# A change to a kernel

A Trainium2 kernel in raw Bass. Each change is traced through the code before it is run; then its result is given, and at the end why.

## The inputs

From the reference program:

~~~python
D_MODEL = 1024
BATCH = 1
SEQ = 512
DEPTH = 1
CHUNK = 64
Q_BLOCK = 128
A_HEADS = 8
A_HEAD_DIM = 64
A_WIDTH = A_HEADS * A_HEAD_DIM
B_HEADS = 8
B_Q_RANK = 256
B_KV_RANK = 128
B_NOPE = 64
B_ROPE = 32
B_V_DIM = 64
B_WIDTH = B_HEADS * B_V_DIM
ROPE_BASE = 10000.0
FFN_HIDDEN = 2816
NORM_EPS = 1e-6
NEG_INF = -1e30
IN_SIZES = (A_WIDTH, A_WIDTH, A_WIDTH, A_HEADS, B_Q_RANK, B_KV_RANK, B_ROPE, D_MODEL, D_MODEL)
IN_WIDTH = 3 * A_WIDTH + A_HEADS + B_Q_RANK + B_KV_RANK + B_ROPE + 2 * D_MODEL
NSA_HEADS = 16
NSA_KV_GROUPS = 2
NSA_HEADS_PER_GROUP = NSA_HEADS // NSA_KV_GROUPS
NSA_HEAD_DIM = 64
CMP_BLOCK = 32
CMP_STRIDE = 16
CMP_HIDDEN = 256
SLC_BLOCK = 64
SLC_TOPN = 16
WINDOW = 512
ROPE_THETA = 500000.0
ROPE_DIM = NSA_HEAD_DIM // 4
FORCED_SCORE = 1.0e4
RET_HEADS = 8
RET_KEY_DIM = 64
RET_VAL_DIM = 128
RET_CHUNK = 128
RET_ROPE_THETA = 10000.0
D_FF = 2816
EPS = 1e-6
GN_EPS = 1e-5
NEG_INF_2 = -1e30
NSA_Q_W = NSA_HEADS * NSA_HEAD_DIM
D_IN = sum(IN_WIDTHS)
def setup_inputs(seed=0):
    out = dict(first_inputs(seed))
    for name, value in second_inputs(seed + 1).items():
        if name != "x":
            out[name + "_2"] = value
    return out
def setup_inputs(seed=0):
    import zlib
    import numpy as np
    out = dict(_drawn_inputs(seed))
    spreads = {}
    factors = {'q_a_norm_g': 8.0,
     'kv_a_norm_g': 6.924,
     'b_gate': 8.0,
     'ffn1_norm_2': 5.867,
     'mix_norm_2': 4.389,
     'cmp_pos_emb_2': 52.201,
     'ret_gn_gain_2': 23.613,
     'ffn2_norm_2': 20.52,
     'final_norm_2': 22.416}
    for name, (base, spread) in spreads.items():
        noise = np.random.default_rng([zlib.crc32(name.encode()), seed]).standard_normal(out[name].shape)
        drawn = base * np.exp(spread * noise) if base else spread * noise
        out[name] = __import__('jax').numpy.asarray(drawn.astype(out[name].dtype))
    for name, factor in factors.items():
        out[name] = (out[name] * factor).astype(out[name].dtype)
    return out
~~~

## The kernel

This version passes the check below. Parts that the changes do not touch are left out, as marked.

~~~python
from contextlib import ExitStack
import numpy as np
import concourse.bass as bass
from concourse import mybir
P = 128
D = 1024
S = 512
KT = D // P
TB = S // P
FF = 2816
FT = FF // P
RING = 4
LOOKAHEAD = 2
CW = KT * P
# ... lines 15 to 20 left out
AX = mybir.AxisListType
# ... lines 22 to 43 left out
COLS = {}
# ... lines 45 to 52 left out
def build_program(nc, stream, xt, cols, tables, rows, decays, pos, w2, out):
    top = ExitStack()
    with top:
        origin = -(-nc.sbuf_base // 32) * 32
        top.enter_context(nc.sbuf_tensor("arena", [P, (nc.sbuf_top - nc.sbuf_base) // 4 - 16], F32))
        def sb(name, shape, dt, at):
            assert origin + at + 4 * int(np.prod(shape[1:])) <= nc.sbuf_usable_end, name
            return nc.alloc_sbuf_tensor_at(name, shape, dt, offset=origin + at)
        def sem(name):
            return top.enter_context(nc.semaphore(name))
        K = 1024
# ... lines 64 to 79 left out
        A0 = 101 * K
# ... lines 81 to 84 left out
        H = S // 2
        HT = KT // 2
# ... lines 87 to 99 left out
        banks = [top.enter_context(nc.psum_tensor(f"bank{b}", [P, S], F32)) for b in range(8)]
# ... lines 101 to 132 left out
        def mm3(to, a_hi, a_lo, b_hi, b_lo, start=True, stop=True):
# ... lines 134 to 136 left out
        def mm2(to, both, first, second, start=True, stop=True):
            nc.tensor.matmul(to, both, first, start=start, stop=False, skip_group_check=True)
            return nc.tensor.matmul(to, both, second, start=False, stop=stop, skip_group_check=True)
        def tile_chunk(slot, to, b_hi, b_lo, at=0, tiles=KT, normed=None):
# ... lines 141 to 204 left out
        def feed_forward(name, factor, gain, source_done, banks_free, joint=None, closing=None, opened=None):
# ... lines 206 to 241 left out
            def pe_part(pe):
# ... lines 243 to 285 left out
                lower, upper, left, right = slice(0, HT), slice(HT, KT), slice(0, H), slice(H, S)
# ... lines 287 to 367 left out
            def act_part(act):
                if joint:
                    act.wait_ge(gains_made, 4)
                for k in range(KT):
                    act.wait_ge(source_done[0], source_done[1] + k)
                    nc.scalar.activation(xn_hi[:, k, :], x[:, k, :], ACT.Identity,
                                         scale=col[:, gain + k:gain + k + 1]).then_inc(m["hi"], 1)
                ahead(high_part, act, first_in, 0)
                for k in range(KT):
# ... lines 377 to 381 left out
                    nc.scalar.activation(squares[:, k % 4, :], x[:, k, :], ACT.Square,
                                         scale=col[:, weight:weight + 1] if joint else 1.0).then_inc(m["squared"], 1)
                ahead(high_part, act, first_in, 2)
                ahead(high_part, act, first_in, 3)
                for k in range(KT):
                    nc.scalar.activation(scaled_x[:, k, :], x[:, k, :], ACT.Identity,
                                         scale=col[:, gain + k:gain + k + 1]).then_inc(c["gate"], 1)
                act.wait_ge(m["summed"], nb["summed"] + 1)
                nc.scalar.activation(norm_r[:], banks[7][:], ACT.Sqrt,
                                     bias=col[:, COLS["eps2" if joint else "eps"]:COLS["eps2" if joint else "eps"] + 1],
                                     scale=1.0 / D).then_inc(m["root"], 1)
# ... lines 393 to 438 left out
                if joint:
                    act.wait_ge(f["summed"], 1)
                    nc.scalar.activation(fin_r[:], banks[7][:], ACT.Sqrt, bias=col[:, COLS["eps"]:COLS["eps"] + 1],
                                         scale=1.0 / D).then_inc(f["root"], 1)
# ... lines 443 to 447 left out
                if lb:
                    eps = col[:, COLS["eps"]:COLS["eps"] + 1]
                    nc.scalar.activation(small[:, 0:1], eps, ACT.Sqrt)
                    for k in range(KT):
# ... lines 452 to 455 left out
                        if opened:
                            nc.scalar.activation(xg_hi[:, k, :], x[:, k, :], ACT.Identity,
                                                 scale=col[:, opened + k:opened + k + 1]).then_inc(m["hi"], 1)
# ... lines 459 to 469 left out
            def dve_part(dve):
# ... lines 471 to 493 left out
                def joined(to, bank, n):
                    nc.vector.tensor_tensor(to, banks[bank][:, 0:H], snaps[:, n], ALU.add).then_inc(c["gated"], 1)
                for t in range(2 * FIRST_BODY):
                    first, second = ((0, 1), (2, 3), (4, 5), (6, 7), (0, 1), (2, 3))[t]
                    to = h[:, t * S:(t + 1) * S]
# ... lines 499 to 645 left out
        def link(eng, s):
            count = [0]
            def step(instruction):
                instruction.then_inc(s, 1)
                count[0] += 1
                eng.wait_ge(s, count[0])
# ... lines 652 to 666 left out
        def scores_rows(qb):
            return slice(OFF[qb], OFF[qb + 1])
        SCORE_ORDER = (0, 2, 1, 3)
        def score_bank(qb):
            return (banks[0][:, 0:P], banks[1][:, 0:2 * P], banks[0][:, P:S], banks[2][:])[qb]
        def at_least(eng, s, n, base=0):
            if n > 0:
                eng.wait_ge(s, n + base)
# ... lines 675 to 687 left out
        c_hi = sb("c_hi", [P, 3, S], F32R, A0 + 40 * K)
        c_lo = sb("c_lo", [P, 3, S], F32R, A0 + 46 * K)
# ... lines 690 to 708 left out
        def attention(q_raw, k_raw, v_raw, y_tile, scale, latent, fg):
# ... lines 710 to 798 left out
            def joined(dve, h):
                dve.wait_ge(s["half"], h + 1 + z["half"])
                r, to = halves(h % 2)[0], h // 2 + y_tile
                apart(dve)
                nc.vector.tensor_tensor(y1[r, to, :], y1[r, to, :], banks[6 + h % 2][r, :], ALU.add).then_inc(s["out"], 1)
# ... lines 804 to 828 left out
            def biased(dve, h):
                for place_of, qb in enumerate(SCORE_ORDER):
# ... lines 831 to 835 left out
                    width = (qb + 1) * P
# ... lines 837 to 882 left out
        def mixer1():
# ... lines 884 to 1019 left out
            def act_part(act):
                for k in range(KT):
# ... lines 1022 to 1025 left out
                    nc.scalar.activation(xn_hi[:, k, :], x[:, k, :], ACT.Identity,
                                         scale=col[:, COLS["mix1"] + k:COLS["mix1"] + k + 1]).then_inc(m["hi"], 1)
# ... lines 1028 to 1037 left out
                nc.scalar.activation(norm_r[:], banks[7][:], ACT.Sqrt, bias=col[:, COLS["eps"]:COLS["eps"] + 1],
                                     scale=1.0 / D).then_inc(m["root"], 1)
# ... lines 1040 to 1064 left out
                for n, width in enumerate((256, 128)):
                    act.wait_ge(m["summed"], b["summed"] + n + 1)
                    nc.scalar.activation(c_r[:, n, :], banks[1 + n][:], ACT.Sqrt, bias=col[:, COLS["eps"]:COLS["eps"] + 1],
                                         scale=1.0 / width).then_inc(m["root"], 1)
# ... lines 1069 to 1118 left out
            def dve_part(dve):
                c = [0]
                def step(instruction):
                    instruction.then_inc(a["rope"], 1)
                    c[0] += 1
                    dve.wait_ge(a["rope"], c[0])
# ... lines 1125 to 1298 left out
        def merged_out(pe, s, c0, fo, m_hi, m_lo, first_gated=0):
            slots = [ready(pe, fo, j) for j in range(2)]
            at_least(pe, s["gated"], first_gated, c0["gated"] + 4)
# ... lines 1302 to 1316 left out
        def merge_one():
# ... lines 1318 to 1370 left out
            def dve_part(dve):
# ... lines 1372 to 1381 left out
                for j in range(KT):
                    ahead(low_part, dve, fo, j)
                    finished(dve, fo, j)
                    nc.vector.tensor_tensor(x[:, j, :], x[:, j, :], banks[j % 4][:], ALU.add).then_inc(s["x"], 1)
            def pool_part(pool):
# ... lines 1387 to 1391 left out
                for T in range(KT):
                    pool.wait_ge(s["gated"], 2 * (T + 1) + 4 + c0["gated"])
                    nc.gpsimd.tensor_tensor(m1_temp(T, 0), m1_temp(T, 0), m1_temp(T, 1), ALU.add).then_inc(s["sum"], 1)
# ... lines 1395 to 1401 left out
        cmp_c = sb("cmp_c", [P, 64], F32, A0 + 8 * K)
        cmp_s = sb("cmp_s", [P, 64], F32, A0 + 8 * K + 256)
# ... lines 1404 to 1411 stand in the diff
        kc_sw = sb("kc_sw", [P, 64], F32, A0 + 14 * K + 256)
        hidden_k = sb("hidden_k", [P, 2, 64], F32, A0 + 15 * K)
        hidden_v = sb("hidden_v", [P, 2, 2, P], F32, A0 + 16 * K)
        a_raw = sb("a_raw", [P, KT, S], F32, A0 + 16 * K)
        nqk = sb("nqk", [P, 12, S], F32, A0 + 32 * K)
        nv = sb("nv", [P, TB, 256], F32, A0 + 56 * K)
# ... lines 1418 to 1432 stand in the diff
        csc = sb("csc", [P, 2, TB, 32], F32, A0 + 100 * K)
        cpad = sb("cpad", [P, 2, TB * (P + 32)], F32, A0 + 101 * K)
        cpt_hi = sb("cpt_hi", [P, S], F32R, 90 * K)
        cpt_lo = sb("cpt_lo", [P, S], F32R, 94 * K)
        c_top, c_total, c_inverse, nguard = (small[:, 32 + 8 * n:40 + 8 * n] for n in range(4))
# ... lines 1438 to 1446 left out
        rv_lo = sb("rv_lo", [P, 2, 2, S], F32R, A0 + 88 * K)
# ... lines 1448 to 1463 left out
        rv_hi_d, rv_lo_d = spill("rv_hi", F32), spill("rv_lo", F32)
# ... lines 1465 to 1473 left out
        def mixer2(n_mix2, x_done, last_sum, recip_done, opened):
            n_act, n_dve, n_pool, n_hi, n_lo = n_mix2
            norm_done = (n_lo[0], n_lo[1] + KT)
            t = {k: sem(f"b2_{k}") for k in ("tables", "v", "gate", "gate_t", "gates", "blk", "hi", "lo", "hid",
                                             "gelu", "kv", "kc", "pad", "pre")}
            k_twice = sem("b2_k_twice")
            def tables_in(pool):
# ... lines 1481 to 1483 left out
                for tile in (nsa_c, nsa_s, ret_c, ret_s, cmp_c, cmp_s, cmp_add, cmp_keep):
                    n = int(np.prod(tile.shape[1:]))
                    to = tile[:].rearrange("p a b -> p (a b)") if len(tile.shape) == 3 else tile[:]
                    pool.dma_start(to, rows[:, at:at + n]).then_inc(t["tables"], 16)
# ... lines 1488 to 1499 left out
                            pe.wait_ge(norm_sems["hi"], opened["hi"] + k + 1)
# ... lines 1501 to 1530 left out
            def place_of(n):
# ... lines 1532 to 1537 left out
            def pe_part(pe):
# ... lines 1539 to 1563 left out
                def compressed_v():
                    pe.wait_ge(t["gelu"], 4)
                    pe.wait_ge(t["kc"], 4)
# ... lines 1567 to 1611 left out
            def act_part(act):
# ... lines 1613 to 1632 left out
                for c in range(8):
# ... lines 1634 to 1636 left out
                    if c == 7:
                        act.wait_ge(t["kc"], 4)
# ... lines 1639 to 1657 left out
                act.wait_ge(t["kc"], 5)
                high_vc(0)
            def dve_part(dve):
# ... lines 1661 to 1663 left out
                def blocks(kv, heads=range(2)):
                    for g in heads:
                        for half in range(2):
                            r = slice(64 * half, 64 * half + 64)
                            view = ck[r, 2 * kv + (g != half), :].rearrange("p (n k two) -> p two k n", k=8, two=2)[:, half]
                            for a in range(2):
                                at = COLS["pos"] + 8 * a
                                emb = col[r, at:at + 8].rearrange("p (k o) -> p k o", o=1).to_broadcast([64, 8, 31])
                                nc.vector.tensor_tensor(blk[r, kv, 8 * a:8 * a + 8, 32 * g:32 * g + 31],
                                                        view[:, :, a:a + 31], emb, ALU.add).then_inc(t["blk"], 1)
# ... lines 1674 to 1681 left out
                nc.vector.tensor_tensor(fold, ident[:, 0:64], ident[:, 64:P], ALU.add)
                for n in range(10):
# ... lines 1684 to 1693 left out
                    finished(dve, *place_of(n))
# ... lines 1695 to 1705 left out
                    if n == 0:
                        dve.wait_ge(t["gate_t"], 1)
                        nc.vector.tensor_copy(gates[:], banks[6][:, 0:192].rearrange("p (t h) -> p t h", t=TB)
                                              ).then_inc(t["gates"], 1)
# ... lines 1710 to 1713 left out
                    if n == 6:
                        dve.wait_ge(t["kv"], 1)
                        nc.vector.stream_shuffle(kc_sw[:], banks[6][:, 128:192], SWAP8).then_inc(t["kc"], 1)
                        nc.vector.tensor_tensor(kc_raw[:], banks[6][:, 128:192], cmp_c[:], ALU.mult).then_inc(t["kc"], 1)
                        dve.wait_ge(t["kc"], 1)
                        nc.vector.tensor_tensor(kc_sw[:], kc_sw[:], cmp_s[:], ALU.mult).then_inc(t["kc"], 1)
                        dve.wait_ge(t["kc"], 3)
                        nc.vector.tensor_tensor(kc_raw[:], kc_raw[:], kc_sw[:], ALU.add).then_inc(t["kc"], 1)
                ahead(low_part, dve, fk, 1)
                dve.wait_ge(t["kv"], 3)
                nc.vector.tensor_copy(vc_raw[:], banks[6][:, 192:448].rearrange("p (g d) -> p g d", g=2)
                                      ).then_inc(t["kc"], 1)
            def pool_part(pool):
                def blocks_low(kv):
                    pool.wait_ge(t["hi"], kv + 1)
                    nc.gpsimd.tensor_tensor(blk_parts[:, kv, :, 1, :], blk[:, kv], blk_parts[:, kv, :, 0, :],
                                            ALU.subtract).then_inc(t["lo"], 1)
                blocks_low(0)
                for n in range(10):
# ... lines 1733 to 1739 left out
                    if n >= 2:
                        nc.gpsimd.tensor_tensor(nqk[:, n - 2, :], nqk[:, n - 2, :], swapped[:, n % 2, :],
                                                ALU.add).then_inc(q["done"], 1)
                    else:
                        for g in range(2):
                            r, tile = slice(64 * g, 64 * g + 64), 2 * n + 8 + g
                            nc.gpsimd.tensor_tensor(nqk[r, tile, :], nqk[r, tile, :], swapped[r, n % 2, :],
                                                    ALU.add).then_inc(q["done"], 1)
# ... lines 1748 to 1751 left out
                    if n == 2:
                        nc.gpsimd.memset(cpad[:], 0.0).then_inc(t["pad"], 1)
# ... lines 1754 to 1761 left out
                low_vc(pool, 0)
            prepare = (act_part, pe_part, dve_part, pool_part)
# ... lines 1764 to 1770 stand in the diff
            z = atts
            fn = FIRST["b2_nsa"]
# ... lines 1773 to 1776 left out
            lower, upper = slice(0, 64), slice(64, P)
            def k_ready(g, part):
# ... lines 1779 to 1810 stand in the diff
                def turn(U, kb):
                    at_least(pe, s["lo"], 4 * U + kb - 1, z["lo"])
                    for qb in range(kb, TB):
                        if kb == 0:
                            pe.wait_ge(s["scaled"], 4 * U + qb + 1 + z["scaled"])
                        last = nc.tensor.transpose(banks[4 + kb % 2][:, (qb - kb) * P:(qb - kb + 1) * P],
                                                   nprob[:, U % 2, OFF[qb] + kb * P:OFF[qb] + (kb + 1) * P], ident[:])
                    last.then_inc(s["turned"], 1)
                def values(U, kb):
                    m = units[U % 4][1]
                    pe.wait_ge(s["lo"], 4 * U + kb + 1 + z["lo"])
                    at = slice(KOFF[kb], KOFF[kb + 1])
# ... lines 1823 to 1830 stand in the diff
                                                   cpad[:, j, qb * P:(qb + 1) * P], ident[:])
                    last.then_inc(s["c_turned"], 1)
                def compressed_values(i, j):
                    pe.wait_ge(s["c_lo"], 2 * i + (j + 1))
                    if j == 0:
                        pe.wait_ge(s["v_lo"], 3 * (i // 4 + 1))
                    at_least(pe, s["out"], 2 * i + j, z["out"])
# ... lines 1838 to 1844 stand in the diff
                                                skip_group_check=True)
                    last.then_inc(s["rv_turned"], 1)
# ... lines 1847 to 1854 left out
                for U in range(UNITS):
                    i, u = U // 4, U % 4
# ... lines 1857 to 1877 stand in the diff
                        pe.wait_ge(s["biased"], 4 * UNITS + z["biased"])
                        first_pe(pe)
# ... lines 1880 to 1882 left out
                        values(U, kb)
                retain[1](pe)
# ... lines 1885 to 1892 stand in the diff
                nc.scalar.activation(kc_b[upper, :], k[upper], ACT.Copy).then_inc(s["k_hi"], 1)
            def high_v(g):
                for m in range(2):
                    nc.scalar.activation(nvs[:, :, m, 0:64], nv[:, :, g * 64 + 128 * m:g * 64 + 128 * m + 64], ACT.Copy
# ... lines 1897 to 1899 left out
            def high_q(i):
                for j in range(2):
                    r = halves(j)[0]
                    nc.scalar.activation(nq[r, j, :], nqk[r, i, :], ACT.Copy).then_inc(s["q_hi"], 1)
            def cross_q(act, i):
                for j in range(2):
                    r, other = halves(j)
                    act.wait_ge(s["q_lo"], 2 * i + j + 1)
                    nc.scalar.activation(nq[other, j, :], q_low[r, :], ACT.Copy).then_inc(s["q_done"], 1)
            def low_q(pool, i):
                if i == 0:
                    pool.wait_ge(x_saved, 16)
                at_least(pool, s["q_done"], 2 * i)
                for j in range(2):
                    r = halves(j)[0]
                    pool.wait_ge(s["q_hi"], 2 * i + j + 1)
                    nc.gpsimd.tensor_tensor(q_low[r, :], nqk[r, i, :], nq[r, j, :], ALU.subtract).then_inc(s["q_lo"], 1)
                    pool.wait_ge(s["q_lo"], 2 * i + j + 1)
            def low_k(pool, g, base):
                for m in range(2):
# ... lines 1920 to 1926 stand in the diff
                for n, (r, to, hi) in enumerate(((lower, kc_b, kc_a), (upper, kc_a, kc_b))):
                    pool.wait_ge(s["k_hi"], base + n + 1)
                    nc.gpsimd.tensor_tensor(to[r, :], k[r], hi[r, :], ALU.subtract).then_inc(s["k_lo"], 1)
                    pool.wait_ge(s["k_lo"], base + n + 1)
            def low_v(pool, g):
                for m in range(2):
                    pool.wait_ge(s["v_hi"], 3 * g + m + 1)
                    nc.gpsimd.tensor_tensor(nvs[:, :, m, 64:P], nv[:, :, g * 64 + 128 * m:g * 64 + 128 * m + 64],
                                            nvs[:, :, m, 0:64], ALU.subtract).then_inc(s["v_lo"], 1)
            def low_vc(pool, g):
                pool.wait_ge(s["v_hi"], 3 * g + 3)
# ... lines 1938 to 1946 stand in the diff
                    at = nprob[:, U % 2, scores_rows(qb)]
                    n = 4 * (U % 2) + qb
                    nc.scalar.activation(at, at, ACT.Exp, bias=neg_top[:, n:n + 1], scale=0.125,
# ... lines 1950 to 1960 stand in the diff
                    act.wait_ge(s["summed"], summed_by(16 * g - 1) + z["summed"])
                    high_v(g)
                    high_vc(g)
                def stage_q(i):
                    at_least(act, s["scored"], 16 * i, z["scored"])
# ... lines 1966 to 1973 left out
                def compressed_high(i, j):
                    act.wait_ge(s["c_turned"], 2 * i + j + 1)
                    at_least(act, s["summed"], 18 * i + (1 if j else -8), z["summed"])
                    nc.scalar.activation(cpt_hi[:], banks[7][:], ACT.Copy).then_inc(s["c_hi"], 1)
                def retained_high(i):
                    act.wait_ge(s["rv_turned"], i + 1)
                    at_least(act, rv_saved, 32 * i)
# ... lines 1981 to 1985 left out
                def save(U):
                    i = U // 4
                    to, saved, dram, function = ((rv_t, None, None, ACT.Copy), None, (ga_out, ga_saved, ga_d, ACT.Copy),
                                                 (gr_out, gr_saved, gr_d, ACT.Silu))[U % 4]
                    finished(act, fn, U)
                    if saved:
                        at_least(act, saved, 16 * i)
                    apart(act)
                    nc.scalar.activation(to[:], banks[3][:], function).then_inc(s["cleared"], 1)
                    if saved:
                        act.wait_ge(s["cleared"], U + 1)
                        act.dma_start(dram[i], to[:]).then_inc(saved, 16)
                act.wait_ge(x_saved, 16)
                act.wait_ge(q["done"], 12)
                for U in range(UNITS):
# ... lines 2001 to 2004 left out
                    if u == 0 and i:
                        output(i - 1, 1)
# ... lines 2007 to 2014 stand in the diff
                    highs(U, (2, 3))
                    if u == 2 and i < 7:
# ... lines 2017 to 2031 stand in the diff
                        act.wait_ge(s["rv_hi"], i + 1)
                        act.dma_start(rv_hi_d[i], rv_hi_out[:].bitcast(F32)).then_inc(rv_saved, 16)
                        act.wait_ge(s["rv_lo"], i + 1)
                        act.dma_start(rv_lo_d[i], rv_lo_out[:].bitcast(F32)).then_inc(rv_saved, 16)
                    if U == 30:
                        act.wait_ge(s["k_lo"], 12)
# ... lines 2038 to 2066 stand in the diff
                n = 4 * (U % 2)
                nc.vector.tensor_scalar(neg_top[:, n:n + 4], top_s[:, n:n + 4], -0.125, None,
                                        ALU.mult).then_inc(s["negated"], 1)
            def scaled(dve, U):
# ... lines 2071 to 2075 left out
                nc.vector.reciprocal(nguard[:, n], nguard[:, n]).then_inc(s["guard"], 1)
                dve.wait_ge(s["guard"], 2 * U + 2)
                nc.vector.tensor_tensor(inverse[:, n], nguard[:, n], gates[:, :, i * 6 + 3 * j + 1 + m],
                                        ALU.mult).then_inc(s["inverse"], 1)
                dve.wait_ge(s["inverse"], U + 1 + z["inverse"])
                for qb in range(TB):
                    at = nprob[:, U % 2, scores_rows(qb)]
# ... lines 2083 to 2089 stand in the diff
                scaled(dve, 0)
            def dve_part(dve):
# ... lines 2092 to 2098 left out
                def joined(i, j):
                    dve.wait_ge(s["half"], 2 * i + j + 1 + z["half"])
                    r = halves(j)[0]
                    apart(dve)
                    nc.vector.tensor_tensor(a_raw[r, i, :], a_raw[r, i, :], banks[6][r, :], ALU.add).then_inc(s["out"], 1)
                def compressed_low(i, j):
                    dve.wait_ge(s["c_hi"], 2 * i + j + 1)
                    nc.vector.tensor_tensor(cpt_lo[:], banks[7][:], cpt_hi[:], ALU.subtract).then_inc(s["c_lo"], 1)
                def retained_low(i):
# ... lines 2108 to 2126 stand in the diff
                    apart(dve)
                    nc.vector.stream_shuffle(r_swap[:], banks[3][:], SWAP16).then_inc(s["r_swapped"], 1)
# ... lines 2129 to 2152 stand in the diff
                    if u == 1:
                        rotate(i)
                retain[2](dve, joined)
            def pool_part(pool):
                pool.wait_ge(q["done"], 12)
                for i in range(8):
# ... lines 2159 to 2170 left out
                    nc.gpsimd.tensor_tensor(r_qk[:, i, :], r_qk[:, i, :], r_swap[:], ALU.add).then_inc(s["r_done"], 1)
# ... lines 2172 to 2177 left out
        def retention(nsa):
            s = {k: sem(f"ret_{k}") for k in ("staged_hi", "staged_lo", "scored", "weighted", "hi", "lo", "summed",
# ... lines 2180 to 2190 left out
            def score_bank(kb):
                return (banks[0][:], banks[1][:, 0:384], banks[2][:, 0:256], banks[1][:, 384:S])[kb]
            def high_qk(act, pair):
                at_least(act, s["scored"], 8 * pair)
# ... lines 2195 to 2197 left out
            def low_qk(pool, pair):
                for n, (to, hi) in enumerate(((rq_lo, rq_hi), (rk_lo, rk_hi))):
                    pool.wait_ge(s["staged_hi"], 2 * pair + n + 1)
                    nc.gpsimd.tensor_tensor(to[:], r_qk[:, 4 * n + pair, :], hi[:], ALU.subtract).then_inc(s["staged_lo"], 1)
# ... lines 2202 to 2214 left out
            def score(pe, h):
                r = slice(64 * (h % 2), 64 * (h % 2) + 64)
                pe.wait_ge(s["staged_lo"], 2 * (h // 2 + 1))
                for n, kb in enumerate(ORDER_K):
                    at_least(pe, s["weighted"], 4 * (h - 1) + (1, 3, 3, 4)[n])
                    mm3(score_bank(kb), rk_hi[r, kb * P:(kb + 1) * P], rk_lo[r, kb * P:(kb + 1) * P],
                        rq_hi[r, kb * P:S], rq_lo[r, kb * P:S]).then_inc(s["scored"], 1)
            def first_pe(pe):
                score(pe, 0)
            def pe_part(pe):
                def values(h):
                    at_least(pe, s["square"], h - 1)
                    pe.wait_ge(rv_in[h // 2 % 2], 32 * (h // 4 + 1))
                    for n, kb in enumerate(ORDER_K):
                        pe.wait_ge(s["lo"], 4 * h + n + 1)
                        w, at = slice(kb * P, (kb + 1) * P), slice(KOFF[kb], KOFF[kb + 1])
                        mm3(banks[6 + h % 2][:, kb * P:S], rv_hi[:, h // 2 % 2, h % 2, w], rv_lo[:, h // 2 % 2, h % 2, w],
# ... lines 2232 to 2238 left out
                def squares_summed(h):
                    pe.wait_ge(s["square"], h + 1)
                    at_least(pe, s["root"], h)
                    nc.tensor.matmul(banks[5][:], ones[:], gn_sq[:], start=True, stop=True).then_inc(s["var"], 1)
                for h in range(HEADS):
# ... lines 2244 to 2250 left out
                    at_least(pe, s["cleared"], h - 1)
# ... lines 2252 to 2261 left out
            def act_part(act):
                def highs(h):
                    for n, kb in enumerate(ORDER_K):
                        act.wait_ge(s["weighted"], 4 * h + n + 1)
                        at_least(act, s["summed"], 4 * (h - 1) + n + 1)
                        nc.scalar.activation(ws_hi[:, KOFF[kb]:KOFF[kb + 1]], weighted[:, KOFF[kb]:KOFF[kb + 1]],
                                             ACT.Copy).then_inc(s["hi"], 1)
                def rooted(h):
                    act.wait_ge(s["var"], h + 1)
                    at_least(act, s["done"], h)
                    nc.scalar.activation(gn_r[:], banks[5][:], ACT.Sqrt, bias=col[:, COLS["gneps"]:COLS["gneps"] + 1],
                                         scale=1.0 / P).then_inc(s["root"], 1)
                def values_in(pair):
# ... lines 2275 to 2278 left out
                    for to, dram in ((rv_hi, rv_hi_d), (rv_lo, rv_lo_d)):
# ... lines 2280 to 2558 left out
def pack_first(a):
    w = a["w_in"][0]
    at = np.cumsum([0, 512, 512, 512, 8, 256, 128, 32, D, D])
# ... lines 2562 to 2568 left out
    gates = np.stack([_tiles(ga), _tiles(gb)], 1).reshape(-1, P, CW)
# ... lines 2570 to 2593 left out
def shape_tables():
    row, at = np.arange(P)[:, None], np.arange(S)[None, :]
# ... lines 2596 to 2603 left out
    at = np.cumsum([0, D, P, P, P, P, P, P, 48, S, S, D, D, D, D])
    (q, kc, vc, ks, vs, kw, vw, g, rq, rk, rv, rg, ga, gr) = (w[:, i:j] for i, j in zip(at[:-1], at[1:]))
# ... lines 2606 to 2617 left out
def second_tables():
    row = np.arange(P) % 64
# ... lines 2620 to 2660 left out
~~~

## The check

Each version is built for the chip and then run in the instruction-level simulator with its race detector on. The run must end, and the outputs must be finite and agree with the reference within bounds. A version can fail by a data race, a semaphore race, a deadlock, NaN or inf, wrong values, a read of memory that it has not written, or a refusal by the build. The simulator fills memory that was never written with NaN and refuses most reads of bytes that still belong to an earlier tile. The race detector takes semaphore waits and drains, with what follows from them, as order. Queue order serves between TensorE's matmuls and transposes, except in the row-tile case below; on another engine it does not order a compute instruction's write after an earlier compute instruction's read, whatever the distance. It also counts as data races, when nothing orders them, two engines on one PSUM bank and 32-partition quadrant, reads included; two matmuls from different row tiles of one tiling mode into one bank and quadrant; and two Pool instructions in which different Q7 cores both read or both write the same 16 partitions, the cores being counted from each operand's start partition. A wait on an engine's compute instruction covers its earlier compute instructions. Most reads of SBUF or PSUM bytes last written under another tensor's name are refused, padding included.

## Change 1, to the kernel above

~~~diff
--- before.py
+++ after.py
@@ -1404,8 +1404,6 @@
         cmp_add = sb("cmp_add", [P, TB, 32], F32, A0 + 8 * K + 512)
         cmp_keep = sb("cmp_keep", [P, TB, 32], F32, A0 + 9 * K)
         gates = sb("gates", [P, TB, 48], F32, A0 + 10 * K)
-        kc_a = sb("kc_a", [P, 32], F32R, A0 + 11 * K)
-        kc_b = sb("kc_b", [P, 32], F32R, A0 + 11 * K + 256)
         vc_raw = sb("vc_raw", [P, 2, P], F32, A0 + 12 * K)
         vcs = sb("vcs", [P, P], F32R, A0 + 13 * K)
         kc_raw = sb("kc_raw", [P, 64], F32, A0 + 14 * K)
@@ -1418,15 +1416,17 @@
         swapped = sb("swapped", [P, 2, S], F32, A0 + 92 * K)
         ck = sb("ck", [P, 4, S], F32, A0 + 60 * K)
         blk = sb("blk", [P, 2, 16, 64], F32, A0 + 68 * K)
-        blk_parts = sb("blk_parts", [P, 2, 16, 2, 64], F32R, A0 + 76 * K)
+        blk_parts = sb("blk_parts", [P, 2, 16, 2, 64], F32R, A0 + 78 * K)
         pre = sb("pre", [P, 2, 256], F32, A0 + 98 * K)
         fold = small[:, 64:128]
         gate_fm = sb("gate_fm", [P, S], F32, A0 + 96 * K)
         nq = sb("nq", [P, 2, S], F32R, A0 + 60 * K)
         q_low = sb("q_low", [P, S], F32, 50 * K)
-        nk_a = sb("nk_a", [P, 2, S], F32R, A0 + 64 * K)
-        nk_b = sb("nk_b", [P, 2, S], F32R, A0 + 68 * K)
-        nvs = sb("nvs", [P, TB, 2, P], F32R, A0 + 72 * K)
+        NC = 32
+        nk_a = sb("nk_a", [P, NC + 2 * S], F32R, A0 + 64 * K)
+        nk_b = sb("nk_b", [P, NC + 2 * S], F32R, A0 + 68 * K + 4 * NC)
+        nvs = sb("nvs", [P, TB, 2, P], F32R, A0 + 72 * K + 8 * NC)
+        kc_a, kc_b = nk_a[:, 0:NC], nk_b[:, 0:NC]
         nprob = sb("nprob", [P, 2, OFF[TB]], F32, A0 + 80 * K)
         npt_hi = sb("npt_hi", [P, OFF[TB]], F32R, A0 + 90 * K)
         npt_lo = sb("npt_lo", [P, OFF[TB]], F32R, A0 + 95 * K)
@@ -1764,7 +1764,7 @@
             return [cmp, prepare, nsa_out[:4]], nsa_out[4]
         def sparse_attention(start):
             s = {k: sem(f"nsa_{k}") for k in ("k_hi", "k_lo", "v_hi", "v_lo", "q_hi", "q_lo", "q_done", "guard",
-                                              "c_scored", "c_dve", "c_exp", "c_turned", "c_hi", "c_lo", "zero",
+                                              "c_dve", "c_exp", "c_turned", "c_hi", "c_lo", "zero",
                                               "cleared", "r_swapped", "r_sines", "r_done", "rv_turned", "rv_hi", "rv_lo")}
             s.update({k: att_sems[k] for k in ("scored", "biased", "negated", "exp", "inverse", "scaled", "turned", "hi", "lo",
                                                "summed", "half", "out")})
@@ -1779,32 +1779,33 @@
                 return 6 if g == 0 else {"kc": 8, 0: 10, 1: 12}[part]
             t, q, k_twice = start
             first_act, first_pool, first_pe, retain = retention(s)
+            NORDER = range(TB)
+            AT_C = (banks[0][:, 0:NC], banks[0][:, NC + P:2 * NC + P], banks[1][:, 0:NC], banks[1][:, NC + 3 * P:2 * NC + 3 * P])
+            def keys(tile, m, r=slice(0, P), width=S):
+                return tile[r, NC + m * S:NC + m * S + width]
+            def rows_bank(qb):
+                return (banks[0][:, NC:NC + P], banks[0][:, 2 * NC + P:2 * NC + 3 * P], banks[1][:, NC:NC + 3 * P],
+                        banks[2][:])[qb]
+            def rows_with_windows(qb):
+                return (banks[0][:, 0:NC + P], banks[0][:, NC + P:2 * NC + 3 * P], banks[1][:, 0:NC + 3 * P])[qb]
             def score(pe, U):
                 j, m = units[U % 4]
                 if U % 16 < 2:
                     pe.wait_ge(s["k_lo"], k_ready(U // 16, m))
                 if U % 4 == 0:
                     pe.wait_ge(s["q_done"], 2 * (U // 4 + 1))
-                for n, qb in enumerate(SCORE_ORDER):
+                for n, qb in enumerate(NORDER):
                     at_least(pe, s["biased"], 4 * (U - 1) + max(n, 1) + 1, z["biased"])
-                    at = slice(qb * P, (qb + 1) * P)
-                    mm2(score_bank(qb), nq[:, j, at], nk_a[:, m, 0:(qb + 1) * P], nk_b[:, m, 0:(qb + 1) * P]
-                        ).then_inc(s["scored"], 1)
-            def compressed_bank(i):
-                return banks[7] if i else banks[3]
-            def compressed_scores(pe, i):
-                pe.wait_ge(s["q_done"], 2 * i + 2)
-                pe.wait_ge(s["k_lo"], k_ready(i // 4, "kc"))
-                at_least(pe, s["rv_lo"], i)
-                for j in range(2):
-                    for qb in range(TB):
-                        at = slice(qb * P, (qb + 1) * P)
-                        last = mm2(compressed_bank(i)[:, (TB * j + qb) * 32:(TB * j + qb + 1) * 32], nq[:, j, at],
-                                   kc_a[:], kc_b[:])
-                    last.then_inc(s["c_scored"], 1)
+                    at, width = slice(qb * P, (qb + 1) * P), (qb + 1) * P
+                    if m == 0 and qb < TB - 1:
+                        last = mm2(rows_with_windows(qb), nq[:, j, at], nk_a[:, 0:NC + width], nk_b[:, 0:NC + width])
+                    else:
+                        last = mm2(rows_bank(qb), nq[:, j, at], keys(nk_a, m, width=width), keys(nk_b, m, width=width))
+                    if m == 0 and qb == TB - 2:
+                        last = mm2(AT_C[TB - 1], nq[:, j, (TB - 1) * P:S], kc_a, kc_b)
+                    last.then_inc(s["scored"], 1)
             def first_scores(pe):
                 pe.wait_ge(q["out"], 12)
-                compressed_scores(pe, 0)
                 score(pe, 0)
             def pe_part(pe):
                 pe.wait_ge(s["zero"], 1)
@@ -1823,8 +1824,8 @@
                     mm2(banks[6][:, kb * P:S], nvs[:, kb, m, :], npt_hi[:, at], npt_lo[:, at], False,
                         m == 1 and kb == TB - 1).then_inc(s["summed"], 1)
                 def compressed_turn(i, j):
-                    if j == 0:
-                        pe.wait_ge(s["c_dve"], 10 * i + 10)
+                    pe.wait_ge(s["c_dve"], 11 * (2 * i + j + 1))
+                    at_least(pe, s["rv_lo"], i + j)
                     at_least(pe, s["c_lo"], 2 * i + j)
                     for qb in range(TB):
                         last = nc.tensor.transpose(banks[7][:, qb * P:(qb + 1) * P],
@@ -1838,7 +1839,7 @@
                     mm2(banks[6][:], vcs[:], cpt_hi[:], cpt_lo[:], True, False).then_inc(s["summed"], 1)
                 def retained_values(i):
                     pe.wait_ge(s["cleared"], 4 * i + 1)
-                    pe.wait_ge(s["c_lo"], 2 * i + 2)
+                    pe.wait_ge(s["c_lo"], 2 * i + 1)
                     for tb in range(TB):
                         at = slice(tb * P, (tb + 1) * P)
                         last = nc.tensor.matmul(banks[7][:, at], rv_t[:, at], centre[:], start=True, stop=True,
@@ -1857,21 +1858,15 @@
                     turn(U, 0)
                     turn(U, 1)
                     if u == 1:
-                        compressed_turn(i, 1)
-                    if u == 2:
                         retained_values(i)
                     slot = ready(pe, fn, U)
-                    if U == 0:
-                        pe.wait_ge(s["c_dve"], 1)
                     at_least(pe, s["cleared"], U)
                     fill(slot, range(0, 4))
                     turn(U, 2)
                     turn(U, 3)
                     fill(slot, range(4, KT)).then_inc(used, 1)
-                    if u == 0:
-                        compressed_turn(i, 0)
-                    if u == 2 and i < 7:
-                        compressed_scores(pe, i + 1)
+                    if u % 2 == 0:
+                        compressed_turn(i, u // 2)
                     if U + 2 < UNITS:
                         score(pe, U + 2)
                     if U == UNITS - 1:
@@ -1885,8 +1880,8 @@
             def high_k(g):
                 for m in range(2):
                     k = nqk[:, g + 8 + 2 * m, :]
-                    nc.scalar.activation(nk_a[lower, m, :], k[lower], ACT.Copy).then_inc(s["k_hi"], 1)
-                    nc.scalar.activation(nk_b[upper, m, :], k[upper], ACT.Copy).then_inc(s["k_hi"], 1)
+                    nc.scalar.activation(keys(nk_a, m, lower), k[lower], ACT.Copy).then_inc(s["k_hi"], 1)
+                    nc.scalar.activation(keys(nk_b, m, upper), k[upper], ACT.Copy).then_inc(s["k_hi"], 1)
             def high_kc(g):
                 k = kc_raw[:, g * 32:(g + 1) * 32]
                 nc.scalar.activation(kc_a[lower, :], k[lower], ACT.Copy).then_inc(s["k_hi"], 1)
@@ -1920,7 +1915,7 @@
                     k = nqk[:, g + 8 + 2 * m, :]
                     for n, (r, to, hi) in enumerate(((lower, nk_b, nk_a), (upper, nk_a, nk_b))):
                         pool.wait_ge(s["k_hi"], base + 2 * m + n + 1)
-                        nc.gpsimd.tensor_tensor(to[r, m, :], k[r], hi[r, m, :], ALU.subtract).then_inc(s["k_lo"], 1)
+                        nc.gpsimd.tensor_tensor(keys(to, m, r), k[r], keys(hi, m, r), ALU.subtract).then_inc(s["k_lo"], 1)
                         pool.wait_ge(s["k_lo"], base + 2 * m + n + 1)
             def low_kc(pool, g, base):
                 k = kc_raw[:, g * 32:(g + 1) * 32]
@@ -1938,9 +1933,9 @@
                 nc.gpsimd.tensor_tensor(vcs[:, 64:P], vc_raw[:, g, 0:64], vcs[:, 0:64], ALU.subtract).then_inc(s["v_lo"], 1)
             def centring(dve):
                 nc.vector.tensor_scalar(centre[:], ident[:], 1.0 / P, None, ALU.subtract).then_inc(s["zero"], 1)
-            def compressed_exps(act, i):
-                act.wait_ge(s["c_dve"], 10 * i + 3)
-                nc.scalar.activation(csc[:], csc[:], ACT.Exp, scale=0.125).then_inc(s["c_exp"], 1)
+            def compressed_exps(act, i, j):
+                act.wait_ge(s["c_dve"], 11 * (2 * i + j) + 5)
+                nc.scalar.activation(csc[:, j], csc[:, j], ACT.Exp, scale=0.125).then_inc(s["c_exp"], 1)
             def exps(act, U, blocks):
                 act.wait_ge(s["negated"], U + 1 + z["negated"])
                 for qb in blocks:
@@ -1950,11 +1945,10 @@
                                          accum_out=total[:, n:n + 1]).then_inc(s["exp"], 1)
             def first_exps(act):
                 exps(act, 0, range(TB))
-                compressed_exps(act, 0)
+                compressed_exps(act, 0, 0)
             def act_part(act):
                 def stage_k(g):
                     at_least(act, s["scored"], 64 * g, z["scored"])
-                    at_least(act, s["c_scored"], 8 * g)
                     high_kc(g)
                     high_k(g)
                 def stage_v(g):
@@ -2007,8 +2001,6 @@
                     if U == 16:
                         stage_v(1)
                     if u == 1:
-                        compressed_high(i, 1)
-                    if u == 2:
                         retained_high(i)
                     if U + 1 < UNITS:
                         exps(act, U + 1, (0, 1, 2))
@@ -2017,15 +2009,17 @@
                         cross_q(act, i + 1)
                     if U + 1 < UNITS:
                         exps(act, U + 1, (3,))
-                    if u == 0:
-                        compressed_high(i, 0)
+                    if u % 2 == 0:
+                        compressed_high(i, u // 2)
                     ahead(high_part, act, fn, U)
                     if u == 1 and i < 7:
                         stage_q(i + 1)
                         if i == 3:
                             stage_k(1)
+                    if u == 1:
+                        compressed_exps(act, i, 1)
                     if u == 3 and i < 7:
-                        compressed_exps(act, i + 1)
+                        compressed_exps(act, i + 1, 0)
                     if u != 1:
                         save(U)
                     if u == 2:
@@ -2038,29 +2032,31 @@
                         first_act(act)
                 output(7, 1)
                 retain[0](act)
-            add = cmp_add[:].rearrange("p (o t) n -> p o t n", o=1).to_broadcast([P, 2, TB, 32])
-            keep = cmp_keep[:].rearrange("p (o t) n -> p o t n", o=1).to_broadcast([P, 2, TB, 32])
-            over = [t.rearrange("p (h t o) -> p h t o", h=2, o=1).to_broadcast([P, 2, TB, 32])
-                    for t in (c_top, c_inverse)]
-            def step(dve, i, instruction, count, wait=True):
+            def of_head(row, j):
+                return row[:, TB * j:TB * j + TB]
+            def over_windows(row, j):
+                return of_head(row, j).rearrange("p (t o) -> p t o", o=1).to_broadcast([P, TB, NC])
+            def step(dve, i, j, instruction, count, wait=True):
                 instruction.then_inc(s["c_dve"], 1)
                 if wait:
-                    dve.wait_ge(s["c_dve"], 10 * i + count)
-            def compressed_shift(dve, i):
-                dve.wait_ge(s["c_scored"], 2 * i + 2)
-                step(dve, i, nc.vector.tensor_tensor(
-                    csc[:], compressed_bank(i)[:, 0:256].rearrange("p (h t n) -> p h t n", h=2, t=TB), add, ALU.add), 1)
-                step(dve, i, nc.vector.tensor_reduce(c_top.rearrange("p (h t) -> p h t", h=2), csc[:], AX.X, ALU.max), 2)
-                step(dve, i, nc.vector.tensor_tensor(csc[:], csc[:], over[0], ALU.subtract), 3, False)
+                    dve.wait_ge(s["c_dve"], 11 * (2 * i + j) + count)
+            def compressed_shift(dve, i, j):
+                dve.wait_ge(s["scored"], 4 * (4 * i + 2 * j) + 3 + z["scored"])
+                near = banks[0][:, 0:2 * (NC + P)].rearrange("p (t w) -> p t w", w=NC + P)[:, :, 0:NC]
+                step(dve, i, j, nc.vector.tensor_tensor(csc[:, j, 0:2], near, cmp_add[:, 0:2], ALU.add), 1, False)
+                for qb in (2, 3):
+                    step(dve, i, j, nc.vector.tensor_tensor(csc[:, j, qb], AT_C[qb], cmp_add[:, qb], ALU.add), qb, qb == 3)
+                step(dve, i, j, nc.vector.tensor_reduce(of_head(c_top, j), csc[:, j], AX.X, ALU.max), 4)
+                step(dve, i, j, nc.vector.tensor_tensor(csc[:, j], csc[:, j], over_windows(c_top, j), ALU.subtract), 5, False)
             def biased(dve, U):
-                for place_of, qb in enumerate(SCORE_ORDER):
+                for place_of, qb in enumerate(NORDER):
                     dve.wait_ge(s["scored"], 4 * U + max(place_of, 1) + 1 + z["scored"])
                     if place_of == 0:
                         at_least(dve, s["turned"], 4 * (U - 1), z["turned"])
                     apart(dve)
                     n = 4 * (U % 2) + qb
                     width = (qb + 1) * P
-                    nc.vector.tensor_tensor_reduce(nprob[:, U % 2, scores_rows(qb)], score_bank(qb),
+                    nc.vector.tensor_tensor_reduce(nprob[:, U % 2, scores_rows(qb)], rows_bank(qb),
                                                    bias_tri[:, S - width:S], 1.0, -3.0e38, ALU.add, ALU.max,
                                                    top_s[:, n:n + 1]).then_inc(s["biased"], 1)
                 dve.wait_ge(s["biased"], 4 * U + 4 + z["biased"])
@@ -2083,7 +2079,7 @@
                     n = 4 * (U % 2) + qb
                     nc.vector.tensor_scalar(at, at, inverse[:, n:n + 1], None, ALU.mult).then_inc(s["scaled"], 1)
             def first_shift(dve):
-                compressed_shift(dve, 0)
+                compressed_shift(dve, 0, 0)
                 biased(dve, 0)
             def first_scaled(dve):
                 dve.wait_ge(t["gates"], 1)
@@ -2108,19 +2104,17 @@
                     dve.wait_ge(s["rv_hi"], i + 1)
                     at_least(dve, rv_saved, 32 * i)
                     nc.vector.tensor_tensor(rv_lo_out[:], banks[7][:], rv_hi_out[:], ALU.subtract).then_inc(s["rv_lo"], 1)
-                def compressed_scale(i):
-                    dve.wait_ge(s["c_exp"], i + 1)
-                    step(dve, i, nc.vector.tensor_tensor(csc[:], csc[:], keep, ALU.mult), 4)
-                    step(dve, i, nc.vector.tensor_reduce(c_total.rearrange("p (h t) -> p h t", h=2), csc[:], AX.X, ALU.add), 5)
-                    step(dve, i, nc.vector.tensor_scalar(c_total, c_total, 1e-20, None, ALU.max), 6)
-                    step(dve, i, nc.vector.reciprocal(c_total, c_total), 7)
-                    step(dve, i, nc.vector.tensor_tensor(
-                        c_inverse.rearrange("p (h t) -> p h t", h=2), c_total.rearrange("p (h t) -> p h t", h=2),
-                        gates[:, :, i * 6:i * 6 + 6].rearrange("p t (h c) -> p h t c", c=3)[:, :, :, 0], ALU.mult), 8)
-                    for j in range(2):
-                        diagonal = cpad[:, j, :].rearrange("p (t w) -> p t w", w=P + 32)[:, :, 0:32]
-                        step(dve, i, nc.vector.tensor_tensor(diagonal, csc[:, j, :, :], over[1][:, j, :, :], ALU.mult), 9 + j,
-                             False)
+                def compressed_scale(i, j):
+                    dve.wait_ge(s["c_exp"], 2 * i + j + 1)
+                    total_c, inverse_c = of_head(c_total, j), of_head(c_inverse, j)
+                    step(dve, i, j, nc.vector.tensor_tensor(csc[:, j], csc[:, j], cmp_keep[:], ALU.mult), 6)
+                    step(dve, i, j, nc.vector.tensor_reduce(total_c, csc[:, j], AX.X, ALU.add), 7)
+                    step(dve, i, j, nc.vector.tensor_scalar(total_c, total_c, 1e-20, None, ALU.max), 8)
+                    step(dve, i, j, nc.vector.reciprocal(total_c, total_c), 9)
+                    step(dve, i, j, nc.vector.tensor_tensor(inverse_c, total_c, gates[:, :, i * 6 + 3 * j], ALU.mult), 10)
+                    diagonal = cpad[:, j, :].rearrange("p (t w) -> p t w", w=P + 32)[:, :, 0:32]
+                    step(dve, i, j, nc.vector.tensor_tensor(diagonal, csc[:, j], over_windows(c_inverse, j), ALU.mult), 11,
+                         False)
                 def rotate(i):
                     finished(dve, fn, 4 * i + 1)
                     at_least(dve, s["r_done"], i)
@@ -2129,24 +2123,24 @@
                     nc.vector.tensor_tensor(r_qk[:, i, :], banks[3][:], ret_c[:], ALU.mult).then_inc(s["cleared"], 1)
                 for U in range(UNITS):
                     i, u = U // 4, U % 4
+                    if u == 1:
+                        compressed_shift(dve, i, 1)
                     if u == 3 and i < 7:
-                        compressed_shift(dve, i + 1)
+                        compressed_shift(dve, i + 1, 0)
                     if U + 1 < UNITS:
                         biased(dve, U + 1)
                     lows(U, (0, 1))
-                    if u == 0:
-                        compressed_scale(i)
-                        if i:
-                            joined(i - 1, 1)
+                    if u % 2 == 0:
+                        compressed_scale(i, u // 2)
+                    if u == 0 and i:
+                        joined(i - 1, 1)
+                    if u == 2:
+                        joined(i, 0)
                     if u == 1:
-                        compressed_low(i, 1)
-                    if u == 2:
                         retained_low(i)
                     lows(U, (2, 3))
-                    if u == 0:
-                        compressed_low(i, 0)
-                    if u == 2:
-                        joined(i, 0)
+                    if u % 2 == 0:
+                        compressed_low(i, u // 2)
                     if U + 1 < UNITS:
                         scaled(dve, U + 1)
                     ahead(low_part, dve, fn, U)
~~~

### Trace

1. Hunks, in order.
 - `kc_a`, `kc_b` as tensors at A0+11K are removed.
 - `blk_parts` moves from A0+76K to A0+78K. `nk_a`, `nk_b` become `[P, 32+1024]`; `nvs` shifts by 256 bytes; `kc_a`, `kc_b` become the first 32 columns of `nk_a`, `nk_b`.
 - Semaphore `c_scored` is removed.
 - `score` takes order 0,1,2,3, with window columns beside the rows in banks 0 and 1. `compressed_scores` (banks 3 and 7) is removed.
 - `compressed_turn` waits for 11 steps per head and for `rv_lo`; `retained_values` waits for `c_lo` at 2i+1.
 - The PE, ACT and DVE loops move compressed work to u = 0 and 2, and retained work to u = 1.
 - Key staging goes through `keys`. `compressed_exps`, `compressed_shift` and `compressed_scale` run per head on `csc[:, j]`.
 - `biased` reads `rows_bank`.

2. Bytes of the new layout, relative to A0, per partition. `nk_a`: 1056*4 = 4224, from 64K to 68K+128. `nk_b`: from 68K+128 to 72K+256. `nvs`: 4*2*128*4 = 4096, from 72K+256 to 76K+256. `nprob` starts at 80K. These four abut without overlap. `kc_a` and the key columns of `nk_a` are also disjoint: 0:32, 32:544 and 544:1056.

3. `blk_parts` is `[P, 2, 16, 2, 64]`: 2*16*2*64*4 = 16384 bytes. Before: 76K to 92K, which ends exactly where `swapped` starts. After: 78K to 94K. `swapped` is `[P, 2, S]` at 92K: 4096 bytes, to 96K. The overlap is 92K to 94K, which is all of `swapped[:, 0, :]`. In `blk_parts` one kv takes 8K, so kv=1 starts at 86K; each row of the 16 takes 512 bytes, so 92K is row 12. The shared bytes are `blk_parts[:, 1, 12:16]`. Are their lifetimes apart?

4. Both tensors belong to the prepare phase. `blocks_low(kv)` on Pool writes `blk_parts[:, kv, :, 1, :]` after `t["hi"]` reaches kv+1, and reads the high half of the same tensor. The rotation in the same `for n in range(10)` uses `swapped[:, n % 2, :]`: the printed Pool lines read it at n=0 and n=1 for the keys, then at n=2..9. Slot 0 is filled for n = 0, 2, 4, 6, 8. The shuffle into it and the place of `blocks_low(1)` are in left-out lines. Slot 0 must be filled before every even n's read, from the first trip to n=8.

5. Which printed line would keep the compressed-value blocks out of that span? The hidden values must be contracted over all 16 rows, rows 12 to 15 included, before `t["gelu"]` can reach 4. PE's `compressed_v` waits for `gelu` at 4 and `kc` at 4, and DVE's `kc` steps stand at n=6 behind `t["kv"]` at 1. DVE reads the value result (`t["kv"]` at 3) only after the loop. So value work is spread through the rotation loop. For the overlap to be harmless, the kv=1 parts would have to be written, completed and last read by PE before the first even filling, between two of them or after the last one's read, with waits against the uses of the slot on either side. Printed waits name other things: `hi` orders ACT before Pool, and `gelu`, `kv` and `kc` carry results forward. The printed lines hold no wait by which a writer of `swapped` before n=8 awaits PE's last read of `blk_parts`, or by which a writer of `blk_parts[:, 1]` awaits Pool's read of `swapped`. The passing layout needed none, the two being disjoint. The suspicion stays open as a strong finding: two users of the same 2 KiB, unordered on the printed lines.

6. Bank geometry. Bank 0: windows 0:32, rows 32:160, windows 160:192, rows 192:448. Bank 1: windows 0:32, rows 32:416, then `AT_C[3]` 416:448. Bank 2: 512 rows. The widest joined matmul has 416 columns, inside one bank. Each `mm2` pair opens with start and closes before the next pair in the same bank, so clearing the bits loses nothing: by the Trainium skill's PSUM page, `first_mm` clears bits over the bank, not data. The columns `near` views are 0:32 and 160:192, as written. This closes.

7. Bank conflicts. PE for n=0 and 1 waits `biased` at 4(U-1)+2, when both bank 0 rows of unit U-1 are read; n=2 waits +3 and n=3 waits +4. DVE's `biased` waits +2, +2, +3, +4, so it enters bank 0 when both pairs are done. `compressed_shift(i, j)` waits `scored` at 4(4i+2j)+3, which includes `AT_C[3]` since that matmul precedes the third increment. It stands before `biased` of the same unit: (0,0) in `first_shift`, (0,1) at U=1 before `biased(2)`, (1,0) at U=3 before `biased(4)`. PE's rewrite therefore waits on a later DVE instruction, which covers the window reads. Closed.

8. Step counts. Shift gives 1, 2, 3, 4, 5 and scale 6 to 11, eleven in all. For (0,0), ACT waits 5 and PE waits 11; for (0,1), 16 and 22; for (7,1), 170 and 176. Counts 1 and 2 carry no wait, but the wait at 3 covers them before the reduce. Scale reads `csc` after `c_exp` at 2i+j+1. A rewrite of `csc[:, j]` comes after the other head's shift, whose wait at its third step covers step 11 of the old read. Closed.

9. Bank 7. Turn (i,0) waits `rv_lo` at i and `c_lo` at 2i; `retained_values(i)` waits `c_lo` at 2i+1; turn (i,1) waits `rv_lo` at i+1 and `c_lo` at 2i+1. With i=3: 3 and 6, then 7, then 4 and 7. The three users alternate. `cpt_hi` is rewritten after `summed` 18i-8 or 18i+1, the count of the previous compressed product. Closed.

10. Deadlock at U=13: ACT's `stage_k(1)` waits `scored` 64, units 0 to 15. PE scores unit 15 at the end of U=13, needing `biased(14)`, which DVE issues at U=13 after `compressed_shift(3, 1)`, itself needing only unit 14's scores from U=12. `compressed_exps(3, 1)` behind that wait is needed only by scale at U=14. No cycle.

11. The removed `pe.wait_ge(s["c_dve"], 1)` at U=0 guarded bank 3, which compressed scores no longer use. The kc staging precedes the keys, so `k_ready(1, 0)` = 10 implies kc at 8. `kc_a` now lies on `ck` tile 2, and the tail of `nk_a` on the first 128 bytes of `blk`; what orders their last readers before the new writers stands partly in left-out lines, so these stay minor open points.

12. Weighing. The attention pipeline closes. The layout fault sits earlier in the run, in prepare: `blk_parts[:, 1, 12:16]` shares bytes with `swapped[:, 0, :]`, used by ACT, Pool, PE and DVE with no complete printed ordering. The forecast is that the race detector reports this first; refusal of a read under another tensor's name would be the second form of the same fault. Some chance remains that left-out waits separate the lifetimes.

Verdict before the run: it fails with a data race (chance of passing: 17 in 100).

### Result

The version failed with a data race.

~~~text
RaceCondition: Single-core race (core 0)
WRITE(blk_parts_141) without proper synchronization with prior op READ(swapped_138) which is Pool instruction #289, but this WRITE is only synchronized with Pool instructions through #280.
Prior Instruction I-16743 :  PL TensorTensor wait:S[b2_q_sines]>=3 out=[dt.float32@nqk_136_set:[[6144, 128], [1, 512]]] in=[dt.float32@nqk_136_set:[[6144, 128], [1, 512]], dt.float32@swapped_138_set:[[1024, 128], [1, 512]]] op=AluOpType.add  update:S[b2_q_done]++1
Current Instruction I-1610 : ACT Activation wait:S[b2_blk]>=16 out=[dt.float32r@blk_parts_141_set+2048:[[4096, 128], [128, 16], [1, 64]]] in=[dt.float32@blk_140_set+1024:[[2048, 128], [1, 1024]], 0, 1, 0] func=ActivationFunctionType.Copy  update:S[b2_hi]++1
  Fil
~~~

## Trying a fix

Step 3 found this overlap: ACT's write at `blk_parts` +2048 is kv=1, against Pool #289's read of `swapped`; ACT is synchronized only through #280. The repair must separate them. At 76K, `blk_parts` meets only `nvs`'s last 256 bytes, so `low_v(0)` needs a wait for compressed K.

~~~diff
--- before.py
+++ after.py
@@ -1417,5 +1417,5 @@
         ck = sb("ck", [P, 4, S], F32, A0 + 60 * K)
         blk = sb("blk", [P, 2, 16, 64], F32, A0 + 68 * K)
-        blk_parts = sb("blk_parts", [P, 2, 16, 2, 64], F32R, A0 + 78 * K)
+        blk_parts = sb("blk_parts", [P, 2, 16, 2, 64], F32R, A0 + 76 * K)
         pre = sb("pre", [P, 2, 256], F32, A0 + 98 * K)
         fold = small[:, 64:128]
@@ -1925,4 +1925,6 @@
                     pool.wait_ge(s["k_lo"], base + n + 1)
             def low_v(pool, g):
+                if g == 0:
+                    pool.wait_ge(t["kv"], 1)
                 for m in range(2):
                     pool.wait_ge(s["v_hi"], 3 * g + m + 1)
~~~

`blk_parts` again ends at 92K, where `swapped` starts. Its first 256 bytes, the high half of K's row 0, meet `nvs[:, 3, 1, 64:128]`, which Pool writes after `kv` reaches 1. That count likely covers PE's reads of the K blocks. The new wait could deadlock if `low_v(0)` stands early in Pool's left-out lines. The new tails over `ck` and `blk` also rest on left-out waits, so a hidden fault remains possible, though passing is favoured. Chance of passing: 77 in 100.

The patched version passed the check.

The run confirms that the overlap was the fault: the patched version passed, though it was not run on a chip. The offset cures it. The need for that wait was guessed from left-out lines; it may add more order than needed. "`blk_parts` meets only `nvs`'s last 256 bytes" is false: `nprob` from 80K, `npt_hi` from 90K and `rv_lo` from 88K also lie over it. No deadlock came.

## Why change 1 failed

The deciding rule is the check's: a write needs a path of waits or drains from another engine's earlier read of the same bytes. Before the change no such path was needed here, because `blk_parts` ended at 92K, where `swapped` starts.

On a chip the race is real too, since the Trainium skill's architecture page says the engines run in parallel and calls unsynced concurrent access to the same memory a real hazard. Damage on hardware was not run.

The trace in hindsight. The forecast was right. Step 3 decided it, and step 5 named the missing wait between a writer of `blk_parts[:, 1]` and Pool's read. Two side remarks are loose: step 2 says that the four tensors abut, but `nvs` ends at 76K+256 and `nprob` starts at 80K; and step 1 puts the compressed work at u = 0 and 2, while the loops issue `compressed_shift` and `compressed_exps` at u = 1 and 3. Step 5 rested partly on left-out lines: where the shuffles and the kv=1 parts are issued is not printed, and the message supplies the ACT wait and the Pool pair. The patched version differs only in the offset and in one wait on `t["kv"]` in `low_v`, so it keeps the layout of steps 2 and 11 (`kc_a` on `ck`, the tail of `nk_a` on `blk`) and the schedule of steps 6 to 10 apart from that wait. Its pass settles those doubts for the simulator.

To carry over. When a tensor at a hand-set offset is moved, add its full byte size to the new start and compare the end with every neighbour. For any overlap, look for waits or drains that order the last read or write of the tensor used earlier before the first write of the one used later; where their uses alternate, look for them both ways.
